# A change to a kernel

A Trainium2 kernel in raw Bass. Each change is traced through the code before it is run; then its result is given, and at the end why.

## The inputs

From the reference program:

~~~python
D_MODEL = 2048
BATCH = 1
SEQ = 512
DEPTH = 1
CHUNK = 64
N_PREV_CHUNKS = 8
BAND = (N_PREV_CHUNKS + 1) * CHUNK
ATTN_HEADS = 8
ATTN_HEAD_DIM = 128
ATTN_WIDTH = ATTN_HEADS * ATTN_HEAD_DIM
REL_CLIP = 128
SSM_WIDTH = D_MODEL // 2
SSM_GROUP = 16
SSM_GROUPS = SSM_WIDTH // SSM_GROUP
SSM_STATE = 64
DT_MIN = 0.001
DT_MAX = 0.1
IN_SPLITS = (ATTN_WIDTH, 2 * ATTN_WIDTH, 3 * ATTN_WIDTH, 3 * ATTN_WIDTH + SSM_WIDTH,
             3 * ATTN_WIDTH + SSM_WIDTH + D_MODEL)
IN_WIDTH = 3 * ATTN_WIDTH + SSM_WIDTH + 2 * D_MODEL
PEER_HEADS = 8
PEER_NKEYS = 128
PEER_EXPERTS = PEER_NKEYS * PEER_NKEYS
PEER_HALF = 128
PEER_QDIM = 2 * PEER_HALF
PEER_TOPK = 16
PEER_BLOCK = 128
PLE_DIM = 256
LN_EPS = 1e-5
kernel_name = "hybrid_chunk_attn_s5_peer_deepnorm"
~~~

The reference program's inputs, by name, type and shape:

~~~text
x: float32 [1, 512, 2048]
p: float32 [1, 1, 512, 256]
ln_in_g: float32 [2048]
ln_in_b: float32 [2048]
w_in: float32 [1, 2048, 8192]
attn_rel_bias: float32 [1, 8, 257]
ssm_lam_re: float32 [1, 64, 64]
ssm_lam_im: float32 [1, 64, 64]
ssm_log_dt: float32 [1, 64]
ssm_b_re: float32 [1, 64, 64, 16]
ssm_b_im: float32 [1, 64, 64, 16]
ssm_c_re: float32 [1, 64, 16, 64]
ssm_c_im: float32 [1, 64, 16, 64]
ssm_d: float32 [1, 64, 16]
w_ssm_glu: float32 [1, 1024, 1024]
w_attn_up: float32 [1, 1024, 2048]
w_ssm_up: float32 [1, 1024, 2048]
w_mix_out: float32 [1, 2048, 2048]
ln1_g: float32 [1, 2048]
ln1_b: float32 [1, 2048]
w_peer_q: float32 [1, 2048, 2048]
peer_sub_keys: float32 [1, 8, 2, 128, 128]
peer_u: float32 [1, 16384, 2048]
peer_v: float32 [1, 16384, 2048]
ple_w_in: float32 [1, 256, 2048]
ple_norm_g: float32 [1, 2048]
ple_w_gate: float32 [1, 2048, 2048]
ln2_g: float32 [1, 2048]
ln2_b: float32 [1, 2048]
~~~

## The kernel

This version passes the check below. Parts that the changes do not touch are left out, as marked.

~~~python
import concourse.bass as bass
import numpy as np
from concourse import mybir
F32 = mybir.dt.float32
F32R = mybir.dt.float32r
U32 = mybir.dt.uint32
ALU = mybir.AluOpType
ACT = mybir.ActivationFunctionType
AX = mybir.AxisListType
P = 128
S = 512
D = 2048
TT = S // P
DC = D // P
HEADS, DH = 8, 128
# ... lines 16 to 23 left out
RH, NK, TOPK = 8, 128, 16
EB = NK
SB = EB // 4
GATES_AT = 2
U_POOL = 16
V_RAWS = 3
TD = TT - 1
SD = TD * P
PAIRS = SB // 2
# ... lines 33 to 46 left out
PICKS = RH * TOPK
TURN_BANKS = 7
PLE_TURNS = (7, 11, 13, 14)
ROWS = 4
# ... lines 51 to 60 left out
N_GLU = 4
N_UP = 16
N_OUT, N_Q, N_GATE = 16, 16, 16
N_U, N_V = 128, 128
AT_GLU = N_IN
AT_UP = AT_GLU + N_GLU
AT_OUT = AT_UP + N_UP
AT_Q = AT_OUT + N_OUT
AT_GATE = AT_Q + N_Q
AT_U = AT_GATE + N_GATE
# ... lines 71 to 73 left out
BLK_UP = BLK_GLU + 2 * N_GLU
BLK_OUT = BLK_UP + 2 * N_UP
BLK_Q = BLK_OUT + N_OUT
BLK_GATE = BLK_Q + N_Q
BLK_U = BLK_GATE + N_GATE
BLK_V = BLK_U + N_U
U_DVE = N_U - U_POOL
EV_Q = BLK_OUT - BLK_GLU
EV_U = EV_Q + N_Q
# ... lines 83 to 96 stand in the diff
    if x < HEAD_STEPS + U_POOL:
        return x - HEAD_STEPS
    return TURN_U.stop + x - HEAD_STEPS - U_POOL
# ... lines 100 to 106 stand in the diff
ROUND = 1.5 * 2.0**23
PI_F32 = 3.1415925
def pair_of(q):
    return slice(2 * (q % 2), 2 * (q % 2) + 2)
def fact(n):
    return float(np.prod(np.arange(1, n + 1, dtype=np.float64)))
# ... lines 113 to 127 left out
def build_trunk(nc, x, p_t, vecs, weights, band_ext, lam_re, lam_im, log_dt, b_in, c_in, d_skip,
                keys_t, ple_w, out):
    kb = 1024
    base = 1152
    ring_at, a_at = base, base + 48 * kb
    c_at = a_at + 64 * kb
    k_at = c_at + 32 * kb
    w_at = k_at + 2 * kb
    def sb(name, shape, at, dt=F32):
        return nc.alloc_sbuf_tensor_at(name, shape, dt, offset=int(at))
    def w(name, shape, at_kb, dt=F32):
        return sb(name, shape, w_at + at_kb * kb, dt)
    raw = [sb(f"raw{i}", [P, SL], ring_at + 8 * kb * i) for i in range(2)]
    whi = [sb(f"whi{i}", [P, SL], ring_at + 16 * kb + 8 * kb * i, F32R) for i in range(2)]
    wlo = [sb(f"wlo{i}", [P, SL], ring_at + 32 * kb + 8 * kb * i, F32R) for i in range(2)]
    h0_hi = sb("h0_hi", [P, DC, S], a_at, F32R)
# ... lines 144 to 150 stand in the diff
    ident = sb("ident", [P, P], k_at)
    iota = sb("iota", [P, P], k_at + 512)
    stat = sb("stat", [P, TT, 4, 6], k_at + 1024)
    lev_t = sb("lev_t", [P, 2, QN], k_at + 1024)
    mv = sb("mv", [P, TT, 2], k_at + 1408)
    std = sb("std", [P, TT], k_at + 1440)
# ... lines 157 to 222 left out
    top_v = w("top_v", [P, TT, TOPK], 75)
    top_i = w("top_i", [P, TT, TOPK], 75.25, U32)
# ... lines 225 to 229 left out
    gates = [sb(f"gates{i}", [P, 2, S], c_at + (16 + 4 * i) * kb) for i in range(2)]
    b_ln_in = sb("b_ln_in", [P, D], c_at + 16 * kb)
    ln_g = sb("ln_g", [P, D], c_at)
    ln_b = sb("ln_b", [P, D], c_at + 8 * kb)
    pw_sb = sb("pw_sb", [P, 2, D], c_at + 16 * kb)
    emb_g = sb("emb_g", [P, D], c_at)
    keys = sb("keys", [P, 2 * RH, NK], c_at + 8 * kb)
    v_all = sb("v_all", [P, TT, 2 * RH, TOPK], c_at + 16 * kb)
    i_all = sb("i_all", [P, TT, 2 * RH, TOPK], c_at + 20 * kb)
    rest = sb("rest", [P, TT, NK], c_at + 24 * kb)
    sel_i = sb("sel_i", [P, TT, P], c_at + 26 * kb)
    sel_j = sb("sel_j", [P, TT, P], c_at + 28 * kb)
    sel_g = sb("sel_g", [P, TT, P], c_at + 30 * kb)
    cand = sb("cand", [P, TT, TOPK, TOPK], c_at)
    cand_rest = sb("cand_rest", [P, TT, TOPK * TOPK], c_at + 4 * kb)
    pos = sb("pos", [P, TT, PICKS], c_at + 24 * kb, U32)
    pos_a = sb("pos_a", [P, TT, PICKS], c_at, U32)
    pos_b = sb("pos_b", [P, TT, PICKS], c_at + 2 * kb, U32)
    pos_af = sb("pos_af", [P, TT, PICKS], c_at + 4 * kb)
    pos_bf = sb("pos_bf", [P, TT, PICKS], c_at + 6 * kb)
    eq_a = sb("eq_a", [P, TT, TOPK, TOPK], c_at + 8 * kb)
    eq_b = sb("eq_b", [P, TT, TOPK, TOPK], c_at + 12 * kb)
    place_f = sb("place_f", [P, TD, PICKS], c_at + 16 * kb)
# ... lines 253 to 258 stand in the diff
             [w("ew_hi10", [P, 4, SD], 24, F32R), w("ew_hi11", [P, 4, SD], 54, F32R)]]
    ew_lo = [[sb(f"ew_lo0{k}", [P, 4, SD], c_at + (6 + 12 * k) * kb, F32R) for k in range(2)],
             [w("ew_lo10", [P, 4, SD], 48, F32R), w("ew_lo11", [P, 4, SD], 60, F32R)]]
    ew = sb("ew", [P, 4, SD], c_at + 24 * kb)
    row = [sb("row0", [P, D], a_at + 56 * kb)] + [w(f"row{i}", [P, D], 8 * (i - 1)) for i in range(1, ROWS)]
    gate_s = [sb(f"gate_s{t}", [P, S], c_at + (8 + 2 * t) * kb) for t in range(TT)]
# ... lines 265 to 267 left out
    u_row = [w(f"u_row{i}", [P, D], at) for i, at in enumerate((24, 56, 64))]
    act_p = w("act_p", [P, PICKS], 75.5)
    pact_u = w("pact_u", [P, PICKS], 75, U32)
    part_u = w("part_u", [P, PICKS], 76.25, U32)
    expert_u = sb("expert_u", [P, PICKS], k_at + 512, U32)
    gate_p, gate_c = sel_g[:, TD, :], sel_g[:, T_PART, :]
    w_c = w("w_c", [P, PICKS], 38)
# ... lines 275 to 295 left out
    y_attn_d = dram("y_attn_d", [HEADS, P, S])
# ... lines 297 to 301 left out
    act_d = dram("act_d", [SB, P, 4, SD])
    gates_d = dram("gates_d", [SB, P, 4, SD])
    v_rows_d = dram("v_rows_d", [SB, 4, P, 4, 512])
    band_d = dram("band_d", [HEADS, P, 2 * P])
    y_d = dram("y_d", [P, CB_G, NC])
    sem = {}
    def sm(name):
        sem[name] = nc.alloc_semaphore(name)
        return sem[name]
# ... lines 311 to 339 left out
    tile_done, out_added, gate_read, gate_used = sm("tile_done"), sm("out_added"), sm("gate_read"), sm("gate_used")
    ple_landed, ln1_landed, pw_done, pw_evac = sm("ple_landed"), sm("ln1_landed"), sm("pw_done"), sm("pw_evac")
# ... lines 342 to 350 left out
    branch_made = sm("branch_made")
    rows_laid, tables_made = sm("rows_laid"), sm("tables_made")
    act_landed, row_used = sm("act_landed"), sm("row_used")
    row_landed = [sm(f"row_landed{i}") for i in range(ROWS)]
    part_used = sm("part_used")
    part_landed = [sm(f"part_landed{i}") for i in range(ROWS)]
# ... lines 357 to 371 stand in the diff
        else:
            others = [u for u in range(TT) if u not in POOL_TILES[first]]
            engine.wait_ge(h_ready, TT * first - pool_count(first) + others.index(t) + 1)
    block = nc.Block()
    with block:
        def lay_rows(queue, sbn, c):
            queue.dma_start(v_rows_d[bass.ds(sbn, 1), :, :, c, :].rearrange("a i p n -> p (a i) n"),
                            weights[bass.ds(AT_V + 4 * sbn + c, 1), :, :].rearrange("a p (i n) -> (a p) i n", i=4)
                            ).then_inc(rows_laid, 16)
# ... lines 381 to 385 left out
        def _(sp):
            def store_rows(tile, n, stored):
                for b in range(4):
                    sp.dma_start(u_rows_d[n * P:(n + 1) * P, 512 * b:512 * (b + 1)].rearrange("(e j) x -> j e x", e=4),
                                 tile[32 * b:32 * (b + 1), :, :, :].rearrange("j e c i -> j e (c i)")
                                 ).then_inc(stored, 16)
            def table_step(x):
                if x > 0:
                    sp.wait_ge(tr_made, 2 * x)
                if x < STEPS:
                    for h in range(2):
# ... lines 397 to 403 stand in the diff
                             ).then_inc(raw_landed[slot], 16)
            sp.dma_start(prm[:, 0, :], lam_re).then_inc(prm_landed, 16)
            sp.dma_start(prm[:, 1, :], lam_im).then_inc(prm_landed, 16)
            for r in range(2):
                sp.dma_start(prm[ST * r:ST * (r + 1), 2, :], log_dt[r].partition_broadcast(ST)
                             ).then_inc(prm_landed, 16)
# ... lines 410 to 420 left out
            sp.dma_start(band_d, bass.AP(band_ext.tensor, 127, [[384, HEADS], [-1, P], [1, 2 * P]])
                         ).then_inc(band_laid, 16)
            sp.wait_ge(band_laid, 16)
            for i in range(HEADS):
                sp.wait_ge(ef_made, i + 1)
                sp.dma_start(c_s[:, :, :, :], c_in[bass.ds(i, 1)].rearrange("a p r q c -> (a p) r q c")
# ... lines 427 to 434 stand in the diff
                        sp.dma_start(band[:, 0:192], bias[:, 0:192]).then_inc(band_landed, 16)
                        sp.dma_start(band[64:P, 192:256], bias[64:P, 192:256]).then_inc(band_landed, 16)
                    if b == 2:
                        sp.wait_ge(u_stored, 16 * (i + 1))
                        for s in range(LC):
                            sp.dma_start(u_sc[GCH * s:GCH * (s + 1), :, :],
# ... lines 441 to 453 left out
                    if b in STEP_AT:
# ... lines 455 to 458 left out
                        if step >= 0:
                            table_step(step)
            def row(j):
                return vecs[j:j + 1, :].rearrange("a d -> (a d)").partition_broadcast(P)
            load_slab(AT_GLU + 2, 0)
            sp.wait_ge(pv_done, HEADS + 1)
            sp.wait_ge(ya_stored, 16 * (HEADS - 1))
            sp.dma_start(ya_land[:, 0:HEADS - 1, :], y_attn_d[0:HEADS - 1].rearrange("h p n -> p h n")).then_inc(ya_landed, 16)
            load_slab(AT_GLU + 3, 1)
            for q in range(-2, UP_STEPS - 2):
                load_slab(AT_UP + 2 + q, q % 2)
                if q >= 0:
                    table_step(HEAD_STEPS + q)
            def load_wide(at, i):
                sp.wait_ge(lo_made, 2 * (at + i) + 1)
                sp.dma_start(raw[i % 2][:, :].rearrange("p (s n) -> p s n", s=4),
                             weights[at + i // 4 * 4:at + i // 4 * 4 + 4, :, i % 4 * 512:(i % 4 + 1) * 512
                                     ].rearrange("s p n -> p s n")).then_inc(raw_landed[i % 2], 16)
            for i in range(3):
                load_wide(AT_OUT, i)
                table_step(HEAD_STEPS + UP_STEPS - 2 + i)
            sp.wait_ge(merged, DC + 1)
            sp.dma_start(b_ln_in[:, :], row(1)).then_inc(ln_in_landed, 16)
# ... lines 482 to 497 stand in the diff
                wait_tile(sp, 1, t)
            sp.wait_ge(pw_evac, 16)
            sp.dma_start(emb_g[:, :], row(4)).then_inc(emb_g_landed, 16)
            sp.dma_start(keys[:, :, :], keys_t).then_inc(keys_landed, 16)
            sp.dma_start(h_td_d, res[:, TD, :]).then_inc(h_td_stored, 16)
            with sp.Fori(AT_Q // 2 + 1, AT_GATE // 2) as j:
                for s in range(2):
                    load_slab(2 * j + s, s)
            for i in range(2):
                load_wide(AT_GATE, i)
            sp.wait_ge(zeros_made, 1)
            for j in range(N_GATE // 2):
                for s in range(2):
                    if j < N_GATE // 2 - 1:
                        load_wide(AT_GATE, 2 + 2 * j + s)
# ... lines 513 to 518 left out
            for e in range(2, U_POOL + 2):
# ... lines 520 to 525 left out
            def load_unit(e, landed):
                sp.wait_ge(dve_lo_made, e - 2 - U_POOL + 1)
                sp.dma_start(raw[e % 2][:, :], weights[bass.ds(AT_U + e, 1), :, :].rearrange("a p n -> (a p) n")
                             ).then_inc(landed, 16)
            for e in range(U_POOL + 2, N_U + 1):
                load_unit(e, raw_landed[e % 2])
                if e - 2 in TURN_U:
                    store_rows(u_tout[e % 2], e - 2, tab_stored[e % 2])
# ... lines 534 to 551 left out
            for t in range(TD):
                sp.wait_ge(gate_placed[t], 16 * PICKS)
# ... lines 554 to 564 left out
            def expert_pair(J, more, follows):
                for m in range(2, 10 if follows else 8):
                    load_expert_slab(J + m // 8, m % 8)
                    if more and m in AUX_AT:
# ... lines 569 to 571 left out
                    if m == 4 and not follows:
                        sp.wait_ge(row_used, PICKS - ROWS + 2)
                        sp.dma_start(ln2_g[:, :], row(5)).then_inc(ln2_landed, 16)
                        sp.dma_start(ln2_b[:, :], row(6)).then_inc(ln2_landed, 16)
# ... lines 576 to 581 left out
            for nth, t in enumerate(LN2_ORDER):
                for half, at in enumerate((slice(0, D),) if nth < TD else (slice(0, HALF), slice(HALF, D))):
# ... lines 584 to 588 left out
        def _(pool):
# ... lines 590 to 593 left out
                      allow_small_or_imprecise_dtypes=True)
            pool.drain()
            pool.affine_select(out=ident[:, :], in_=ident[:, :], compare_op=ALU.not_equal, fill=1.0, base=0,
                               pattern=[[-1, P]], channel_multiplier=1).then_inc(ident_made, 1)
            pool.sem_inc(lo_made, 3)
            for counter, credits in ((evac, 2), (mt_turned, 2), (mt_used, 2), (v_added, V_EACH), (blk_done, 1),
# ... lines 600 to 606 stand in the diff
                pool.tensor_scalar(prm[:, 19, :], a, scalar, None, op0)
                pool.drain()
                pool.tensor_tensor(out_, prm[:, 19, :], b, op1)
            def series(acc, y, y2, coeffs, last):
                pool.tensor_scalar(acc, y2, coeffs[0], None, ALU.mult)
                for c in coeffs[1:-1]:
# ... lines 613 to 618 left out
            reg = {n: prm[:, j, :] for j, n in enumerate(names)}
# ... lines 620 to 679 left out
            def low_parts(first, end):
                with pool.Fori(first, end) as j:
                    for slot in range(2):
                        low_part(j, slot)
            low_parts(2, (AT_U + U_POOL) // 2)
            places_d = gates_d.rearrange("a p b t -> (a p b t)").unsqueeze(1)
            pool.wait_ge(places_made, 1)
            pool.wait_ge(zeros_laid, 16 * SB)
            def scatter(n):
# ... lines 689 to 697 stand in the diff
                    pool.wait_ge(u_used, k - U_ROWS + 1)
                pool.indirect_dma_start(out=u_row[k % U_ROWS][:, :], out_offset=None, in_=u_rows_d,
                                        in_offset=bass.IndirectOffsetOnAxis(ap=expert_u[:, k:k + 1], axis=0)
                                        ).then_inc(u_row_landed[k % U_ROWS], 16)
# ... lines 702 to 709 stand in the diff
                for n in range(scatters_before(k), scatters_before(k + 1) if k + 1 < PICKS else TD * PICKS):
                    scatter(n)
            experts_d = v_rows_d.rearrange("a i p c n -> (a i p) (c n)")
            parts = weights.rearrange("a p (i n) -> (a p i) n", n=512)
            cells_d = act_d.rearrange("a p b t -> (a p b t)").unsqueeze(1)
            def gather_act(k):
                pool.indirect_dma_start(out=w_c[:, k:k + 1], out_offset=None, in_=cells_d,
                                        in_offset=bass.IndirectOffsetOnAxis(ap=pact_u[:, k:k + 1], axis=0)
                                        ).then_inc(act_landed, 16)
            def gather_row(k):
                pool.indirect_dma_start(out=row[k % ROWS][:, :], out_offset=None, in_=experts_d,
                                        in_offset=bass.IndirectOffsetOnAxis(ap=expert_u[:, k:k + 1], axis=0)
                                        ).then_inc(row_landed[k % ROWS], 16)
            def gather_part(k):
                pool.indirect_dma_start(out=part_row[k % ROWS][:, :], out_offset=None, in_=parts,
                                        in_offset=bass.IndirectOffsetOnAxis(ap=part_u[:, k:k + 1], axis=0)
                                        ).then_inc(part_landed[k % ROWS], 16)
            pool.wait_ge(rows_laid, 16 * N_V)
            pool.wait_ge(u_used, PICKS)
# ... lines 729 to 734 left out
            for k in range(PICKS):
# ... lines 736 to 742 left out
                if k + 8 < PICKS:
# ... lines 744 to 747 left out
        def _(act):
            copy = ACT.Copy
            def normalise(tiles, first, t, nth=None):
                act.wait_ge(rstd_ready, TT * first + (t if nth is None else nth) + 1)
                act.activation(tiles[:, t, :], tiles[:, t, :], ACT.Identity, bias=shift[:, t:t + 1],
                               scale=rstd[:, t:t + 1]).then_inc(xn_ready, 1)
            def std_of(first, t, nth=None):
                act.wait_ge(var_ready, TT * first + (t if nth is None else nth) + 1)
# ... lines 756 to 797 left out
            def head(i, begins, ends=False):
# ... lines 799 to 817 left out
                def exps(t):
                    n = (t + 1) * P
                    act.wait_ge(max_made, TT * i + t + 2)
                    act.activation(prob[:, t, 0:n], prob[:, t, 0:n], ACT.Exp, bias=neg_max[:, t:t + 1],
                                   accum_out=row_sum[:, t:t + 1]).then_inc(exp_made, 1)
# ... lines 823 to 904 left out
                if ends:
                    act.activation(ya_land[:, HEADS - 1, :], ps_y[:, :], copy).then_inc(branch_made, 1)
# ... lines 907 to 911 left out
            with act.Fori(1, HEADS - 1) as i:
                head(i, False)
            head(HEADS - 1, False, True)
            act.wait_ge(g_stored[0], 16 * (2 * HEADS + 1))
            act.wait_ge(g_stored[1], 16 * (2 * HEADS + 1))
            act.wait_ge(branch_made, 2 * HEADS)
# ... lines 918 to 921 left out
            def next_hi(at, j, s, used_sem, used):
                slot = (s + 1) % 2
                act.wait_ge(raw_landed[slot], 16 * (at // 2 + j + 1 + s))
                act.wait_ge(used_sem, used)
                for half in range(2):
                    part = slice(half * HALF, (half + 1) * HALF)
                    act.activation(whi[slot][:, part], raw[slot][:, part], copy).then_inc(hi_made, 1)
            for j in range(N_GLU // 2):
                for s in range(2):
# ... lines 931 to 937 stand in the diff
                        act.activation(glu_s[half][:, :], ps_p[half][:, :], ACT.Sigmoid).then_inc(evac, 1)
                if j == 0:
                    attention_hi()
            def load_gates(d, k):
                for h in range(2):
                    act.dma_start(gates[k][:, h, :], gate_d[bass.ds(d + DC * h, 1)].rearrange("a p n -> (a p) n")
# ... lines 944 to 949 left out
                    next_hi(AT_UP, j, s, blk_done, BLK_UP + 2 * d)
                    act.wait_ge(merged, d + 1)
                    if not (last and s == 1):
                        load_gates(d + 1, (s + 1) % 2)
                    act.wait_ge(gates_landed[s], 32 * (j + 1))
                    act.activation(gates[s][:, :, :], gates[s][:, :, :], ACT.Sigmoid).then_inc(sig_made, 1)
# ... lines 956 to 969 stand in the diff
                        if more is not None:
                            more(o)
            for s in range(2):
                next_hi(AT_OUT, 0, s, blk_done, BLK_OUT + s)
                act.wait_ge(h0_stored, 16 * TT)
                for t in (2 * s, 2 * s + 1):
                    act.dma_start(res[:, t, :], h0_d[t]).then_inc(res_landed[s], 16)
            with act.Fori(1, N_OUT // 2) as j:
                for s in range(2):
                    next_hi(AT_OUT, j, s, blk_done, BLK_OUT + 2 * j + s)
# ... lines 980 to 991 left out
            for q in range(2, 16):
                embedding_out(q)
                if q in PLE_TURNS:
                    turned_hi(PLE_TURNS.index(q))
            def squares(o):
                act.drain()
# ... lines 998 to 1005 stand in the diff
                act.wait_ge(blk_done, BLK_GATE + 4 * g + 4)
                for t in range(TT):
                    act.wait_ge(gate_used, 4 * g + t + 1)
# ... lines 1009 to 1016 stand in the diff
            def expert_hi(slot, landed):
                act.wait_ge(raw_landed[slot], 16 * landed)
                for half in range(2):
                    part = slice(half * HALF, (half + 1) * HALF)
                    act.activation(whi[slot][:, part], raw[slot][:, part], copy).then_inc(hi_made, 1)
            def experts(j, lays):
                for s in range(4):
                    e = 4 * j + s
# ... lines 1025 to 1031 stand in the diff
                    act.activation(act_o[s % 2][:, :], ps_u[s % 2][:, 0:SD], ACT.Gelu_apprx_tanh).then_inc(evac, 1)
                    act.drain()
                    act.dma_start(act_d[bass.ds(j, 1), :, s, :].rearrange("a p t -> (a p) t"),
                                  act_o[s % 2][:, :]).then_inc(act_stored[s % 2], 16)
            with act.Fori(0, GATES_AT - 1) as j:
                experts(j, True)
            act.wait_ge(picks_made, 1)
            act.activation(sel_g[:, :, :], sel_g[:, :, :], ACT.Exp).then_inc(exps_made, 1)
            with act.Fori(GATES_AT - 1, U_LAYS) as j:
                experts(j, True)
            with act.Fori(U_LAYS, SB) as j:
                experts(j, False)
            act.wait_ge(u_used, PICKS)
# ... lines 1045 to 1069 left out
            for nth, t in enumerate(LN2_ORDER[1:]):
                std_of(2, t, nth + 1)
        @block.tensor
        def _(pe):
            def block_of(bank, slot, n, rhs_hi, rhs_lo, chunk_ready=None, by_dve=None):
                if by_dve is not None:
                    pe.wait_ge(dve_lo_made, by_dve + 1)
                for half in range(2):
                    if by_dve is None:
                        pe.wait_ge(lo_made, 2 * n + half + 4)
                    for c in range(8 * half, 8 * half + 8):
                        cols = slice(c * P, (c + 1) * P)
                        if chunk_ready is not None:
# ... lines 1083 to 1099 left out
            def merged_ready(c):
                if c == 0:
                    pe.wait_ge(merged, DC - 2 + 1)
                elif c >= DC - 2:
                    pe.wait_ge(merged, c + 2)
            def wide_group(at, g, banks, left_hi, left_lo, ready=None, by_tile=False):
                for i in range(4):
# ... lines 1107 to 1119 left out
                    else:
                        for c in range(4):
                            if ready is not None:
# ... lines 1123 to 1235 left out
            with pe.Fori(1, HEADS - 1) as i:
                head(i, False, True)
            head(HEADS - 1, False, False)
            def two_blocks(n, slot, blk, rhs, pieces=False):
                for half in range(2):
# ... lines 1241 to 1245 left out
                    for n_th, c in enumerate(GLU_ORDER if pieces else range(WC)):
# ... lines 1247 to 1254 left out
            with pe.Fori(0, N_GLU // 2) as j:
# ... lines 1256 to 1258 left out
            with pe.Fori(0, DC // 2) as j:
                for s in range(2):
                    two_blocks(AT_UP + 2 * j + s, s, BLK_UP + 4 * j + 2 * s, [(ya_hi, ya_lo), (y2_hi, y2_lo)])
            for g in range(4):
                pe.wait_ge(out_added, 4 * g + 4)
                if g == 1:
                    pe.wait_ge(evac, EV_Q + 2)
                wide_group(AT_OUT, g, out_banks[g % 2], lambda t, k: m_hi[:, k, t * P:(t + 1) * P],
                           lambda t, k: m_lo[:, k, t * P:(t + 1) * P], merged_ready if g == 0 else None, g == 3)
            pe.wait_ge(out_added, 8 + 12)
# ... lines 1269 to 1291 left out
            with pe.Fori(0, DC // 2 - 1) as j:
# ... lines 1293 to 1300 left out
            with pe.Fori(0, 2) as j:
                for z in range(2):
                    g = 2 * j + z
                    pe.wait_ge(gate_read, 4 * g + 4)
                    if z == 1:
                        pe.wait_ge(mt_used, N_Q + 2)
                    wide_group(AT_GATE, g, gate_banks[z], lambda t, k: h1_hi[:, t, k, :], lambda t, k: h1_lo[:, t, k, :])
            pe.wait_ge(gate_read, 8 + 12)
            def experts(j, by_dve):
                for s in range(4):
                    e = 4 * j + s
                    pe.wait_ge(evac, EV_U + e + 1)
                    block_of(beside(ps_u[s % 2], TD), s % 2, AT_U + e, lambda c: tokens(h1_hi, c, TD),
                             lambda c: tokens(h1_lo, c, TD), None, e - U_POOL if by_dve else None)
            with pe.Fori(0, U_POOL // 4) as j:
                experts(j, False)
            with pe.Fori(U_POOL // 4, SB) as j:
# ... lines 1318 to 1352 left out
            with pe.Fori(1, PAIRS // 2 - 1) as j:
# ... lines 1354 to 1358 left out
        def _(dve):
# ... lines 1360 to 1367 left out
            def scale(first, t, nth=None):
                dve.wait_ge(std_ready, TT * first + (t if nth is None else nth) + 1)
# ... lines 1370 to 1373 left out
            def gain(tiles, g, first, t, nth=None):
                dve.wait_ge(xn_ready, TT * (first - 1) + (t if nth is None else nth) + 1)
# ... lines 1376 to 1391 left out
            def ts(o, a, s0, s1, op0, op1=None):
                return dve.tensor_scalar(o, a, s0, s1, op0, op1) if op1 is not None else dve.tensor_scalar(o, a, s0, s1, op0)
# ... lines 1394 to 1460 left out
                by = [pow_up[:, ri, :, lo:lo + 1].to_broadcast([P, QN, n]) for ri in range(2)]
                ta, tb = (in_map[:, 0, z, 0:QN * n].rearrange("p (q n) -> p q n", n=n) for z in range(2))
                cmul(dve, pow_up[:, 0, :, lo + 1:lo + n + 1], pow_up[:, 1, :, lo + 1:lo + n + 1],
                     [pow_up[:, ri, :, 1:n + 1] for ri in range(2)], by, ta, tb)
            dve.sem_inc(pow_made, 1)
            for m in range(LC + 1):
# ... lines 1467 to 1477 stand in the diff
                    if not begins or r >= 3:
                        turn_slab(7 * i + r - 3)
                dve.wait_ge(pv_done, i + 1)
                sl = bass.ds(CB_Q * i, CB_Q)
                dve.tensor_copy(pow_up_s[:, :, :, :], pow_up[:, :, sl, :])
                dve.tensor_copy(pow_dn_s[:, :, :, :], pow_dn[:, :, sl, :])
# ... lines 1484 to 1507 left out
                dve.wait_ge(k_zeroed, 33)
                dve.tensor_copy(k_tab[:, :, :], ps_x[0:2 * GCH, :].rearrange("p (q n) -> p q n", q=CB_Q))
                for r in range(2):
                    dve.drain()
                    last = tt(k_tab[:, :, 0:GCH], k_tab[:, :, 0:GCH], d_diag[:, :, r, :], ALU.add)
                last.then_inc(k_made, 1)
# ... lines 1514 to 1519 stand in the diff
                    n = NC - 2**k
                    src = h_st[:, :, :, 1:1 + n]
                    ta, tb = (z[:, 0:512].rearrange("p (r q n) -> p r q n", r=2, q=CB_Q)[:, :, :, 0:n]
                              for z in (t1, t2))
                    a_re, a_im = (lev_s[:, ri, :, k:k + 1].unsqueeze(1).to_broadcast([P, 2, CB_Q, n])
                                  for ri in range(2))
                    tt(ta, src, a_re, ALU.mult)
                    tt(tb, src, a_im, ALU.mult)
                    dve.drain()
                    tt(ta[:, 0], ta[:, 0], tb[:, 1], ALU.subtract)
# ... lines 1530 to 1537 stand in the diff
                    dve.memset(h_pair[rows, :, :, 1 - r, :], 0.0)
                    last = dve.tensor_copy(h_pair[rows, :, :, r, :], h_st[rows, :, :, 0:NC])
                last.then_inc(scanned, 1)
                dve.drain()
                dve.wait_ge(band_landed, 32 * (i + 1))
                def bias_and_max(t):
# ... lines 1544 to 1561 left out
                    dve.tensor_scalar(prob[:, t, 0:n], prob[:, t, 0:n], row_rec[:, t:t + 1], None,
                                      ALU.mult).then_inc(prob_made, 1)
                bias_and_max(0)
                bias_and_max(1)
                divide(0)
                divide(1)
# ... lines 1568 to 1576 stand in the diff
                mixer_head(i, False)
            dve.wait_ge(y_done, HEADS)
            for n_th, c in enumerate(GLU_ORDER):
                if c == 5:
                    dve.wait_ge(y_landed, 128 * HEADS)
                elif c in (1, 2):
                    dve.wait_ge(g_stored[c - 1], 16 * (2 * HEADS + 1))
                elif c == 6:
                    dve.wait_ge(branch_made, 2 * HEADS - 1)
# ... lines 1586 to 1597 left out
            for j in range(WC // 2):
                if j == 2:
                    attention_lo()
                for s in range(2):
                    m = 2 * j + s
                    dve.wait_ge(evac, m + 3)
                    at = bass.ds(m, 1)
                    y3 = glu_y[:, :].unsqueeze(1)
                    tt(y3, y_ssm[:, at, :], glu_s[s][:, :].unsqueeze(1), ALU.mult)
# ... lines 1607 to 1613 stand in the diff
                    dve.wait_ge(blk_done, BLK_UP + 2 * d + 1)
                    tt(up_a[:, :], ps_p[0][:, :], gates[s][:, 0, :], ALU.mult).then_inc(evac, 1)
                    dve.wait_ge(blk_done, BLK_UP + 2 * d + 2)
                    tt(up_s[:, :], ps_p[1][:, :], gates[s][:, 1, :], ALU.mult).then_inc(evac, 1)
                    dve.drain()
                    tt(up_m[:, :], up_a[:, :], up_s[:, :], ALU.add)
# ... lines 1620 to 1626 stand in the diff
                dve.wait_ge(res_landed[t // 2], 32)
                bias(res, b_ln_in, t)
            dve.drain()
            def out_tile(g, t):
                part = res[:, t, 512 * g:512 * (g + 1)]
# ... lines 1632 to 1639 stand in the diff
                dve.drain()
                for t in range(TT):
                    quarter(res, t, g)
            for t in range(TT):
                if t < TD:
                    dve.wait_ge(tile_done, t + 1)
                else:
                    dve.wait_ge(blk_done, BLK_OUT + N_OUT)
# ... lines 1648 to 1654 left out
                if t == 2:
                    dve.wait_ge(ln1_landed, 32)
                    gain(res, ln_g, 1, 0)
            bias(res, ln_b, 0)
            scale(1, TD)
            for t in range(1, TT):
                gain(res, ln_g, 1, t)
                bias(res, ln_b, t)
            turned_lo()
            def top16(src, other, vals, idx, tiles, after=None):
# ... lines 1665 to 1671 left out
                if after is not None:
# ... lines 1673 to 1680 left out
            def best_keys(first, end):
                with dve.Fori(first, end) as j:
# ... lines 1683 to 1714 left out
            def head_picks(j, embed):
                wide = [P, TT, TOPK, TOPK]
# ... lines 1717 to 1728 left out
                at = bass.ds(j * TOPK, TOPK)
                tt(sel_g[:, :, at], top_v[:, :, :], top_v[:, :, 0:1].to_broadcast([P, TT, TOPK]), ALU.subtract)
# ... lines 1731 to 1735 left out
            with dve.Fori(1, RH // 2) as g:
# ... lines 1737 to 1747 left out
            with dve.Fori(0, RH) as j:
                at, one, two = bass.ds(j * TOPK, TOPK), bass.ds(2 * j, 1), bass.ds(2 * j + 1, 1)
                wide = [P, TT, TOPK, TOPK]
                for t in range(TT):
                    for eq, of in ((eq_a, pos_af), (eq_b, pos_bf)):
                        tt(eq[:, t, :, :], iota[:, 0:TOPK].unsqueeze(1).to_broadcast([P, TOPK, TOPK]),
                           of[:, t, at].unsqueeze(2).to_broadcast([P, TOPK, TOPK]), ALU.is_equal)
# ... lines 1755 to 1762 left out
            g4 = sel_g[:, :, :].rearrange("p t (r k) -> p (t r) k", k=TOPK)
# ... lines 1764 to 1767 left out
            tt(g4, g4, gate_rec[:, :].unsqueeze(2).to_broadcast([P, TT * RH, TOPK]), ALU.mult)
# ... lines 1769 to 1776 left out
            dve.scalar_tensor_tensor(place_f[:, :, :], sel_j[:, 0:TD, :], 4.0, pos_bf[:, 0:TD, :], ALU.mult, ALU.add)
            dve.drain()
            dve.scalar_tensor_tensor(place_f[:, :, :], pos_af[:, 0:TD, :], float(4 * P), place_f[:, :, :], ALU.mult,
                                     ALU.add)
            dve.drain()
            dve.scalar_tensor_tensor(part_f[:, :], pos_af[:, T_PART, :], float(3 * 4 * P), place_f[:, T_PART, :],
# ... lines 1783 to 1785 left out
            for t in range(TD):
                dve.tensor_scalar(place_f[:, t, :], place_f[:, t, :], float(SD), lane[:, t:t + 1], ALU.mult, ALU.add)
            dve.drain()
            dve.tensor_copy(place_u[:, :, :], place_f[:, :, :]).then_inc(places_made, 1)
# ... lines 1790 to 1813 left out
            def turn_unit(e):
                n = (e - U_POOL) // 2
                dve.wait_ge(raw_landed[e % 2], 16 * ((AT_U + e) // 2 + 1))
                if n > 0:
                    dve.wait_ge(tab_stored[e % 2], 64 * n)
                dve.transpose(out=u_tout[e % 2][:, :, :, :].rearrange("p e c i -> p c e i"),
                              in_=raw[e % 2][:, :].rearrange("p (c e j) -> p c e j", c=DC, e=4))
            def dot(k):
# ... lines 1822 to 1833 stand in the diff
            for k in range(dots, PICKS):
                dot(k)
            dve.drain()
            low_part(0, 0)
            for q in range(4):
                first_weights(q)
# ... lines 1840 to 1847 left out
            def add_row():
                k = len(rows_added)
                if k == PICKS:
# ... lines 1851 to 1853 left out
                dve.scalar_tensor_tensor(res[:, TD, :], row[k % ROWS][:, :], act_p[:, k:k + 1], res[:, TD, :],
                                         ALU.mult, ALU.add).then_inc(row_used, 1)
                rows_added.append(k)
            def add_part():
                k = len(parts_added)
                if k == PICKS:
# ... lines 1860 to 1950 left out
            add_both(PICKS - len(rows_added))
# ... lines 1952 to 1999 left out
def _slabs(i):
    order = [b for h in range(HEADS)
             for b in (24 + h, h, 8 + h, 16 + h, 32 + 4 * h, 33 + 4 * h, 34 + 4 * h, 35 + 4 * h)]
    parts = [_blocks(i["w_in"][0], DC)[order].reshape(N_IN, P, SL)]
    glu = _blocks(i["w_ssm_glu"][0], WC).reshape(N_GLU, 2, P, HALF).transpose(0, 2, 1, 3)
    parts.append(glu.reshape(N_GLU, P, SL))
# ... lines 2006 to 2010 left out
    parts.append(i["peer_v"][0].reshape(SB, 4, P, 4, 512).transpose(0, 3, 2, 1, 4).reshape(N_V, P, SL))
# ... lines 2012 to 2014 left out
def kernel(**inputs):
# ... lines 2016 to 2020 left out
    c_c = np.stack([i["ssm_c_re"][0], i["ssm_c_im"][0]]).reshape(2, HEADS, CB_Q, 2, GCH, ST)
    names = ("ln_in_g", "ln_in_b", "ln1_g", "ln1_b", "ple_norm_g", "ln2_g", "ln2_b")
    arrays = {
# ... lines 2024 to 2032 left out
        "c_in": c_c.transpose(1, 3, 5, 0, 2, 4).reshape(HEADS, P, 2, CB_Q, GCH),
# ... lines 2034 to 2044 left out
~~~

## The check

Each version is built for the chip and then run in the instruction-level simulator with its race detector on. The run must end, and the outputs must be finite and agree with the reference within bounds. A version can fail by a data race, a semaphore race, a deadlock, NaN or inf, wrong values, a read of memory that it has not written, or a refusal by the build. The simulator fills memory that was never written with NaN and refuses most reads of bytes that still belong to an earlier tile.

## Change 1, to the kernel above

~~~diff
--- before.py
+++ after.py
@@ -83,14 +83,19 @@
 RAW_V = AT_V // 2
 HI_LATE = 2 * (AT_U + U_POOL)
 HEAD_STEPS = 7 * HEADS - 3
-UP_STEPS, OUT_STEPS = 16, 12
+UP_STEPS, OUT_STEPS = 16, 9
 STEPS = HEAD_STEPS + UP_STEPS + OUT_STEPS
 TURN_U = range(U_POOL, N_U - STEPS + U_POOL)
 TURNED = [len([e for e in TURN_U if e % 2 == k]) for k in range(2)]
 STEP_AT = (0, 1, 2, 3, 5, 6, 7)
 U_ROWS = 3
-U_LAYS = SB - HEADS - N_GLU // 2 - (N_Q // 2 - 1) - N_GATE // 2
-FIRST_SCATTERS = 200
+HEAD_LAYS = 6
+GLU_LAYS_AT = HEAD_LAYS * HEADS // 4
+Q_LAYS_AT = GLU_LAYS_AT + N_GLU // 2
+GATE_LAYS_AT = Q_LAYS_AT + N_Q // 2
+U_LAYS_AT = GATE_LAYS_AT + N_GATE // 4
+U_LAYS = (SB - U_LAYS_AT) // 2
+FIRST_SCATTERS = 215
 def step_slab(x):
     if x < HEAD_STEPS:
         return N_U - HEAD_STEPS + x
@@ -100,7 +105,7 @@
 def scatters_before(k):
     return min(TD * PICKS, FIRST_SCATTERS + (3 * k + 1) // 2)
 def dot_slab(k):
-    return 67 + 4 * k // 7
+    return TURN_U.stop + 3 + 4 * k // 9
 TWO_PI_1 = 6.28125
 TWO_PI_2 = float(np.round((2 * np.pi - TWO_PI_1) * 2.0**19) / 2.0**19)
 TWO_PI_3 = float(2 * np.pi - TWO_PI_1 - TWO_PI_2)
@@ -144,7 +149,7 @@
     h0_lo = sb("h0_lo", [P, DC, S], a_at + 32 * kb, F32R)
     xt = sb("xt", [P, TT, D], c_at)
     tin = [sb(f"tin{h}", [P, HALF], c_at + 4 * h * kb) for h in range(2)]
-    tout = sb("tout", [P, 4, DC, 32], c_at + 8 * kb)
+    tout = [sb(f"tout{k}", [P, 4, DC, 32], c_at + at * kb) for k, at in enumerate((8, 24))]
     u_tout = [sb(f"u_tout{k}", [P, 4, DC, 32], c_at + 8 * k * kb) for k in range(2)]
     ya_land = w("ya_land", [P, WC, S], 40)
     y_ssm = sb("y_ssm", [P, WC, S], c_at + 16 * kb)
@@ -253,6 +258,8 @@
     place_u = sb("place_u", [P, TD, PICKS], c_at + 18 * kb, U32)
     part_f = sb("part_f", [P, PICKS], c_at + 20 * kb)
     expert_f = sb("expert_f", [P, PICKS], c_at + 20.5 * kb)
+    gate_all = sb("gate_all", [P, TD, PICKS], c_at + 21 * kb)
+    same = sb("same", [P, TD, PICKS], c_at + 22.5 * kb)
     act_in = [sb(f"act_in{k}", [P, 4, SD], a_at + (32 + 12 * k) * kb) for k in range(2)]
     gate_in = [sb(f"gate_in{k}", [P, 4, SD], a_at + (38 + 12 * k) * kb) for k in range(2)]
     ew_hi = [[sb(f"ew_hi0{k}", [P, 4, SD], c_at + 12 * k * kb, F32R) for k in range(2)],
@@ -357,15 +364,21 @@
     dve_lo_made = sm("dve_lo_made")
     v_landed = [sm(f"v_landed{i}") for i in range(V_RAWS)]
     tin_landed = [sm("tin_landed0"), sm("tin_landed1")]
-    tr_made, tout_stored = sm("tr_made"), sm("tout_stored")
+    tr_made = sm("tr_made")
+    tout_stored = [sm("tout_stored0"), sm("tout_stored1")]
     tab_stored = [sm("tab_stored0"), sm("tab_stored1")]
     ya_stored, ya_landed = sm("ya_stored"), sm("ya_landed")
     h_td_stored, h_tok_landed = sm("h_td_stored"), sm("h_tok_landed")
     u_row_landed = [sm(f"u_row_landed{i}") for i in range(U_ROWS)]
     u_used, acts_made = sm("u_used"), sm("acts_made")
+    gates_summed = sm("gates_summed")
     ew_mul, ew_hi_made = sm("ew_mul"), sm("ew_hi_made")
     def pool_count(first):
         return sum(len(POOL_TILES[n]) for n in range(first))
+    def turned_in(x):
+        q = x - HEAD_STEPS
+        return (0, x) if q < 0 else (1, q // 2) if q % 2 == 0 else (0, HEAD_STEPS + q // 2)
+    TOUTS = [HEAD_STEPS + (STEPS - HEAD_STEPS) // 2, (STEPS - HEAD_STEPS + 1) // 2]
     def wait_tile(engine, first, t):
         if t in POOL_TILES[first]:
             engine.wait_ge(pool_h_ready, pool_count(first) + POOL_TILES[first].index(t) + 1)
@@ -397,7 +410,8 @@
                         sp.dma_start(tin[h][:, :], weights[AT_U + step_slab(x), :, HALF * h:HALF * (h + 1)]
                                      ).then_inc(tin_landed[h], 16)
                 if x > 0:
-                    store_rows(tout, step_slab(x - 1), tout_stored)
+                    k = turned_in(x - 1)[0]
+                    store_rows(tout[k], step_slab(x - 1), tout_stored[k])
             def load_slab(n, slot):
                 sp.wait_ge(lo_made, 2 * n + 1)
                 sp.dma_start(raw[slot][:, :], weights[bass.ds(n, 1), :, :].rearrange("a p n -> (a p) n")
@@ -427,8 +441,8 @@
                              ).then_inc(c_landed, 16)
                 for b in range(8):
                     load_slab(8 * i + b + 2, b % 2)
-                    if b % 2 == 1:
-                        lay_rows(sp, i, b // 2)
+                    if b < HEAD_LAYS:
+                        lay_rows(sp, (HEAD_LAYS * i + b) // 4, (HEAD_LAYS * i + b) % 4)
                     if b == 1:
                         sp.wait_ge(max_made, TT * i + 1)
                         bias = band_d[bass.ds(i, 1)].rearrange("a p n -> (a p) n")
@@ -482,16 +496,16 @@
             for i in range(3, N_OUT - 4):
                 load_wide(AT_OUT, i)
                 table_step(HEAD_STEPS + UP_STEPS - 2 + i)
+            load_wide(AT_OUT, N_OUT - 4)
+            for k in range(2):
+                sp.wait_ge(tout_stored[k], 64 * TOUTS[k] + 64 * (1 - k))
+            sp.dma_start(ln_g[:, :], row(2)).then_inc(ln1_landed, 16)
+            sp.dma_start(ln_b[:, :], row(3)).then_inc(ln1_landed, 16)
             sp.wait_ge(h_ready, TT)
             sp.dma_start(pw_sb[:, :, :], ple_w).then_inc(ple_landed, 16)
             sp.dma_start(p_sb[:, :, :], p_t).then_inc(ple_landed, 16)
-            for i in range(N_OUT - 4, N_OUT):
+            for i in range(N_OUT - 3, N_OUT):
                 load_wide(AT_OUT, i)
-                if HEAD_STEPS + UP_STEPS - 2 + i <= STEPS:
-                    table_step(HEAD_STEPS + UP_STEPS - 2 + i)
-            sp.wait_ge(tout_stored, 64 * (STEPS + 1))
-            sp.dma_start(ln_g[:, :], row(2)).then_inc(ln1_landed, 16)
-            sp.dma_start(ln_b[:, :], row(3)).then_inc(ln1_landed, 16)
             for i in range(2):
                 load_slab(AT_Q + i, i)
             for t in (2, 3):
@@ -600,7 +614,7 @@
                                      (ef_made, 1), (max_made, 1), (pv_done, 1),
                                      (glu_made, 1), (merged, 1), (ew_made, 1), (v_done, 1), (g_stored[0], 16),
                                      (g_stored[1], 16), (k_stored, 16), (act_stored[0], 16), (act_stored[1], 16),
-                                     (tout_stored, 64), (out_added, 8),
+                                     (tout_stored[0], 64), (out_added, 8),
                                      (gate_read, 8), (gate_used, 4)):
                 pool.sem_inc(counter, credits)
             def scalar_then(out_, a, scalar, b, op0, op1):
@@ -689,9 +703,11 @@
                 k, t = n // TD, n % TD
                 if k % TOPK == 0 and k > 0:
                     pool.wait_ge(gate_placed[t], 16 * k)
+                if k >= TOPK and t == 0:
+                    pool.wait_ge(gates_summed, TD * (k - TOPK + 1))
                 pool.indirect_dma_start(out=places_d,
                                         out_offset=bass.IndirectOffsetOnAxis(ap=place_u[:, t, k:k + 1], axis=0),
-                                        in_=sel_g[:, t, k:k + 1], in_offset=None, compute_op=ALU.add
+                                        in_=(sel_g if k < TOPK else gate_all)[:, t, k:k + 1], in_offset=None
                                         ).then_inc(gate_placed[t], 16)
             def gather_u(k):
                 if k >= U_ROWS:
@@ -702,8 +718,8 @@
             for n in range(FIRST_SCATTERS):
                 scatter(n)
             pool.wait_ge(tables_made, 1)
-            pool.wait_ge(tout_stored, 64 * (STEPS + 1))
             for k in range(2):
+                pool.wait_ge(tout_stored[k], 64 * TOUTS[k] + 64 * (1 - k))
                 pool.wait_ge(tab_stored[k], 64 * TURNED[k])
             for k in range(PICKS):
                 gather_u(k)
@@ -931,7 +947,7 @@
                     m = 4 * j + 2 * s
                     next_hi(AT_GLU, j, s, blk_done, BLK_GLU + m)
                     for c in range(2):
-                        lay_rows(act, HEADS + j, 2 * s + c)
+                        lay_rows(act, GLU_LAYS_AT + j, 2 * s + c)
                     act.wait_ge(glu_made, m + 1)
                     for half in range(2):
                         act.wait_ge(blk_done, BLK_GLU + m + half + 1)
@@ -956,14 +972,13 @@
             with act.Fori(0, DC // 2 - 1) as j:
                 up_pair(j, False)
             up_pair(DC // 2 - 1, True)
-            def queries(start, end, more=None, lays=True):
+            def queries(start, end, more=None):
                 with act.Fori(start, end) as j:
                     for s in range(2):
                         o = 2 * j + s
                         next_hi(AT_Q, j, s, blk_done, BLK_Q + o)
-                        if lays:
-                            for c in range(2):
-                                lay_rows(act, HEADS + N_GLU // 2 + j, 2 * s + c)
+                        for c in range(2):
+                            lay_rows(act, Q_LAYS_AT + j, 2 * s + c)
                         act.wait_ge(blk_done, BLK_Q + o + 1)
                         act.wait_ge(mt_turned, o + 1)
                         act.activation(mt[s][:, :], ps_p[s][:, :], copy).then_inc(evac, 1)
@@ -998,8 +1013,7 @@
                 act.activation(junk[:, :], emb[:, :, :].rearrange("p t d -> p (t d)")[:, bass.ds(o * 1024, 1024)],
                                ACT.Square, accum_out=sq_sum[:, bass.ds(o, 1)]).then_inc(sq_made, 1)
             queries(0, DC // 4, squares)
-            queries(DC // 4, DC // 2 - 1)
-            queries(DC // 2 - 1, DC // 2, None, False)
+            queries(DC // 4, DC // 2)
             act.wait_ge(ms_ready, 1)
             act.activation(sq_tot[:, :], sq_tot[:, :], ACT.Sqrt).then_inc(rms_ready, 1)
             def gates_of(g):
@@ -1009,8 +1023,7 @@
                     act.activation(gate_s[t][:, :], gate_banks[g % 2][t][:, :], ACT.Sigmoid).then_inc(gate_read, 1)
             for o in range(N_GATE):
                 next_hi(AT_GATE, o // 2, o % 2, blk_done, BLK_GATE + o)
-                for c in range(2):
-                    lay_rows(act, HEADS + N_GLU // 2 + N_Q // 2 - 1 + o // 2, 2 * (o % 2) + c)
+                lay_rows(act, GATE_LAYS_AT + o // 4, o % 4)
                 if o % 4 == 0 and o > 0:
                     gates_of(o // 4 - 1)
             gates_of(3)
@@ -1025,7 +1038,8 @@
                     act.wait_ge(blk_done, BLK_U + e)
                     expert_hi((s + 1) % 2, AT_U // 2 + 2 * j + (s + 1) // 2 + 1)
                     if lays:
-                        lay_rows(act, j + SB - U_LAYS, s)
+                        for c in range(2):
+                            lay_rows(act, 2 * j + U_LAYS_AT + s // 2, 2 * (s % 2) + c)
                     act.wait_ge(blk_done, BLK_U + e + 1)
                     act.wait_ge(mt_turned, N_Q + 2)
                     act.wait_ge(act_stored[s % 2], 16 * (2 * j + s // 2) + 16)
@@ -1467,11 +1481,14 @@
                 dve.tensor_copy(pow_dn[:, :, :, LC - m:LC - m + 1], pow_up[:, :, :, m:m + 1])
             dve.drain()
             dve.wait_ge(bb_made, 1)
-            def turn_slab(x):
-                dve.wait_ge(tout_stored, 64 * x + 64)
+            def turn_slab(x, k=0, used=None):
+                if k == 0:
+                    dve.wait_ge(tout_stored[0], 64 * (x if used is None else used) + 64)
+                elif used > 0:
+                    dve.wait_ge(tout_stored[1], 64 * used)
                 for h in range(2):
                     dve.wait_ge(tin_landed[h], 16 * x + 16)
-                    dve.transpose(out=tout[:, :, 8 * h:8 * h + 8, :].rearrange("p e c i -> p c e i"),
+                    dve.transpose(out=tout[k][:, :, 8 * h:8 * h + 8, :].rearrange("p e c i -> p c e i"),
                                   in_=tin[h][:, :].rearrange("p (c e j) -> p c e j", c=8, e=4)).then_inc(tr_made, 1)
             def mixer_head(i, begins):
                 def slot(r):
@@ -1514,6 +1531,7 @@
                 dve.wait_ge(lev_made, 1)
                 dve.tensor_copy(lev_s[:, :, :, :], lev[:, :, sl, :])
                 slot(2)
+                slot(3)
                 dve.drain()
                 dve.wait_ge(h_filled, i + 1)
                 for k in range(6):
@@ -1530,8 +1548,6 @@
                     tt(ta[:, 1], ta[:, 1], tb[:, 0], ALU.add)
                     dve.drain()
                     tt(h_st[:, :, :, 1 + 2**k:], h_st[:, :, :, 1 + 2**k:], ta, ALU.add)
-                    if k == 2:
-                        slot(3)
                     dve.drain()
                 for r in range(2):
                     rows = slice(ST * r, ST * (r + 1))
@@ -1568,9 +1584,9 @@
                 slot(4)
                 bias_and_max(2)
                 bias_and_max(3)
+                slot(5)
                 divide(2)
                 divide(3)
-                slot(5)
                 slot(6)
             mixer_head(0, True)
             with dve.Fori(1, HEADS) as i:
@@ -1607,7 +1623,7 @@
                     dve.drain()
                     split(y3, y2_hi[:, at, :], y2_lo[:, at, :]).then_inc(glu_made, 1)
                     dve.drain()
-            with dve.Fori(0, DC // 2) as j:
+            for j in range(DC // 2):
                 for s in range(2):
                     d = 2 * j + s
                     dve.wait_ge(sig_made, d + 1)
@@ -1620,7 +1636,7 @@
                     dve.drain()
                     at = bass.ds(d, 1)
                     split(up_m[:, :].unsqueeze(1), m_hi[:, at, :], m_lo[:, at, :]).then_inc(merged, 1)
-                    turn_slab(HEAD_STEPS + d)
+                    turn_slab(HEAD_STEPS + d, *turned_in(HEAD_STEPS + d))
                     dve.drain()
             dve.wait_ge(ln_in_landed, 32)
             for t in range(TT):
@@ -1632,8 +1648,9 @@
                 dve.scalar_tensor_tensor(part, part, ALPHA, out_banks[g % 2][t][:, :], ALU.mult,
                                          ALU.add).then_inc(out_added, 1)
             for g in range(3):
-                for n in range(4):
-                    turn_slab(HEAD_STEPS + UP_STEPS + 4 * g + n)
+                for n in range(3):
+                    x = HEAD_STEPS + UP_STEPS + 3 * g + n
+                    turn_slab(x, *turned_in(x))
                 dve.wait_ge(blk_done, BLK_OUT + 4 * g + 4)
                 for t in range(TT):
                     out_tile(g, t)
@@ -1822,12 +1839,22 @@
                 dve.wait_ge(u_row_landed[k % U_ROWS], 16 * (k // U_ROWS + 1))
                 dve.scalar_tensor_tensor(u_row[k % U_ROWS][:, :], u_row[k % U_ROWS][:, :], 1.0, h_tok[:, :], ALU.mult,
                                          ALU.mult, accum_out=act_p[:, k:k + 1]).then_inc(u_used, 1)
+            def sum_gates(k):
+                n = k // TOPK * TOPK + TOPK
+                dve.drain()
+                for t in range(TD):
+                    dve.scalar_tensor_tensor(same[:, t, 0:n], place_f[:, t, 0:n], place_f[:, t, k:k + 1], sel_g[:, t, 0:n],
+                                             ALU.is_equal, ALU.mult, accum_out=gate_all[:, t, k:k + 1]
+                                             ).then_inc(gates_summed, 1)
             dve.wait_ge(h_tok_landed, 64)
-            dots = 0
+            dots, sums = 0, TOPK
             for e in range(U_POOL, N_U):
                 if e in TURN_U:
                     turn_unit(e)
                 low_part_of(e - U_POOL, e % 2, raw[e % 2])
+                while sums < min(PICKS, TOPK + 3 * (e - U_POOL + 1)):
+                    sum_gates(sums)
+                    sums += 1
                 while dots < PICKS and dot_slab(dots) <= e:
                     dot(dots)
                     dots += 1
~~~

### Trace

1. Hunks, in diff order.
 - Constants: `OUT_STEPS` 9, the lay offsets, `FIRST_SCATTERS` 215, `dot_slab`.
 - `tout` becomes two 8 KiB buffers at `c_at` + 8 and + 24 KiB; `gate_all` and `same` are new at + 21 and + 22.5 KiB.
 - `tout_stored` becomes two semaphores; `gates_summed` and `turned_in`/`TOUTS` are new.
 - SP: `table_step` stores from `tout[k]`, six lays per head, `ln_g`/`ln_b` loads moved ahead of `pw_sb`.
 - Pool: credit on `tout_stored[0]`; scatter writes plainly instead of adding; new waits.
 - ACT: lays redistributed over GLU, queries, gates and experts.
 - DVE: `turn_slab` arguments, slots 3 and 5 moved, up loop unrolled, three turns per output group, `sum_gates`.

2. Table coverage. `HEAD_STEPS` = 53 and `STEPS` = 53+16+9 = 78, so `TURN_U` = 16..65. `step_slab` gives 75..127 for x<53, 0..15 for x = 53..68, and 66..74 for x = 69..77. With 16..65 that is each of 128 slabs once.

3. Lays. SB = 32. Heads lay 6·8 = 48 (last: i=7, b=5, 47 → sbn 11, c 3). GLU starts at 12 (8 lays), queries at 14 (32), gates at 22 (16, last sbn 25), experts at 26. `U_LAYS` = 3, and j=2, s=3 gives 2·2+26+1 = 31 with c = 2, 3. The sum 48+8+32+16+24 = 128 meets `pool.wait_ge(rows_laid, 16 * N_V)`.

4. Which table steps does SP issue? The up loop gives 53..66, `range(3)` gives 67..69, `range(3, N_OUT - 4)` gives 70..78. At x = 78 nothing is loaded and the slab of x = 77 is stored, so none is missing.

5. Counts on the two `tout` semaphores. Head: k=0, wait 64x+64 with a 64 credit, so x stores are done. x=53: q=0, k=1, used 0, no wait. x=54: k=0, used 53, wait 3456, met once 53 stores and the credit are in. x=75: q=22, k=1, used 11, wait 704, reached when x=73 is stored. x=77: k=1, used 12. Totals: 53+12 = 65 and 13, so the final waits 64·65+64 and 64·13 match exactly. Each semaphore has one store group in flight, because the next turn into that buffer waits for the previous group.

6. Could SP and DVE lock in the output phase? `table_step(78)` at i=11 waits `tr_made` 156, the turn of x=77, which DVE makes at g=2 before its third `blk_done` wait. That needs output group 1, slabs 4..7, all loaded by i=7. `table_step(76)` at i=9 needs turn 75, again after group 1. `table_step(73)` at i=6 needs turn 72, after group 0. Slabs 13..15, now behind the `tout_stored` waits, serve only group 3. There is no cycle.

7. Bytes of `tout[1]`, `c_at`+24..32. `y_ssm` covers +16..32 and is read by `tt(y3, y_ssm[:, at, :], ...)` on DVE, with `dve.drain()` closing each GLU pass, before turn 53. `gates` and `b_ln_in` end at +24. `pw_sb` takes +16..32, and its load follows both `tout_stored` waits and `h_ready`. `ln_b` over `tout[0]` and `ln_g` over `tin` follow both `tout_stored` waits; a store of x implies its transposes read `tin`. Some SBUF names are in left-out lines.

8. Moved slots. Slot 3 now precedes `dve.wait_ge(h_filled, i + 1)`. Does SP's b=3 step need scan results? Formerly the slot sat inside the scan at k=2, and scan passes 0 to 2 increment nothing, so no new wait can close on them. Slot 5 now precedes `divide(2)` and `divide(3)`, which increment `prob_made`. Its `tin` comes from SP at b=6, behind `load_slab`, which needs the low part of slab 8i+6 and hence PE's use of slab 8i+4. Whether PE puts that block behind the transposes of `prob` 2 and 3 is in left-out lines. This stays an open risk, not a finding.

9. Up loop unrolled. `turned_in` needs a Python integer and d now is one; heads call `turn_slab` with a register but keep k=0 and used=None. SP's head loop is `for i in range(HEADS)`, so its x is an integer too.

10. Plain scatter values. Within a head, the 16 picks of a token name distinct places. `sum_gates(k)` takes n = k//16·16+16 columns, so `gate_all[t,k]` sums the gates of every pick up to that head whose place equals that of k. At k%16 == 0 Pool waits `gate_placed[t]` ≥ 16k, the full count of all earlier writes of that tile, so the later head's cumulative sum lands last. `place_f` is (place)·384+lane, below 32·128·4·384 = 6,291,456, hence exact in fp32, and the equality is sound. Columns 0..15 of `gate_all` are never read, since k<16 takes `sel_g`.

11. Is a `gate_all` column written before its scatter? `sum_gates(k)` leaves `gates_summed` at 3(k−15); the wait at t=0 is 3(k−15). It covers t=1, 2, which follow in Pool order. For k=16 that is 3, for k=127 336.

12. Does Pool's longer first run stall DVE? n=214 is k=71, t=1, needing 168 increments. DVE reaches `sum_gates(71)` at e=34 (16+57 = 73). All sums end at e=53 (16+114 = 130). The first dot is at e = 69, after the last turned slab 65, which SP stores on its e=67 trip. Dot 127 is at 69+56 = 125. Before e=69 the shown DVE loop waits on nothing Pool does after its scatters begin. Gather k's later scatters need only sums already made, and n saturates at 384 before k=127.

13. Bytes and legality of the sums. `gate_all` is 3·128·4 = 1536 B, +21..22.5; `same` +22.5..24; `expert_f` ends at +21. `i_all` (+20..24) belongs to key selection, finished before `places_made`. `ew_lo01` (+18..24) comes later and already covers `place_u`, which the same scatters read; SP waits `gate_placed[t]` in full, and ACT waits `u_used` 128. `place_f` shares bytes with `ew_hi01` (+12..18) and its last read is at e=53, before the dots. The instruction has the form of `dot`: SBUF fp32 inputs, a [P,1] scalar and an accumulator output. The Trainium skill's Vector page says a same-engine read after write needs ordering; `dve.drain()` opens each `sum_gates`, which also separates successive writes of `same`.

14. Duplicate indices inside one scatter: the Trainium skill's DMA page requires unique destination indices within one DMA. Each scatter sends one element per partition, and the lane term makes the 128 indices distinct. Different t name different tokens.

15. Weighing. No fault follows from the printed lines. The riskiest new access is the plain scatter from `gate_all`, closed by `pool.wait_ge(gates_summed, TD * (k - TOPK + 1))` and by the `gate_placed[t]` wait. What remains is slot 5 against unseen PE order (a hang) and unseen SBUF names at `c_at`+21..32 (a race). The forecast is a pass.

Verdict before the run: it passes the check (chance of passing: 79 in 100).

### Result

The version passed the check. It also gave the right result on a Trainium2 chip.

## Why change 1 passed

A near version failed with a data race:

~~~text
RaceCondition: Single-core race (core 0)
WRITE(same_176) without proper synchronization with prior op WRITE(same_176) which is DVE instruction #1799, but this WRITE is only synchronized with DVE instructions through #1793.
[cut]
~~~

From that version to this one:

~~~diff
--- before.py
+++ after.py
@@ -260,5 +260,5 @@
     expert_f = sb("expert_f", [P, PICKS], c_at + 20.5 * kb)
     gate_all = sb("gate_all", [P, TD, PICKS], c_at + 21 * kb)
-    same = sb("same", [P, PICKS], c_at + 22.5 * kb)
+    same = sb("same", [P, TD, PICKS], c_at + 22.5 * kb)
     act_in = [sb(f"act_in{k}", [P, 4, SD], a_at + (32 + 12 * k) * kb) for k in range(2)]
     gate_in = [sb(f"gate_in{k}", [P, 4, SD], a_at + (38 + 12 * k) * kb) for k in range(2)]
@@ -1842,6 +1842,7 @@
             def sum_gates(k):
                 n = k // TOPK * TOPK + TOPK
+                dve.drain()
                 for t in range(TD):
-                    dve.scalar_tensor_tensor(same[:, 0:n], place_f[:, t, 0:n], place_f[:, t, k:k + 1], sel_g[:, t, 0:n],
+                    dve.scalar_tensor_tensor(same[:, t, 0:n], place_f[:, t, 0:n], place_f[:, t, k:k + 1], sel_g[:, t, 0:n],
                                              ALU.is_equal, ALU.mult, accum_out=gate_all[:, t, k:k + 1]
                                              ).then_inc(gates_summed, 1)
~~~

The easiest place to break is the scratch output of `sum_gates`. Each call issues three `scalar_tensor_tensor` instructions in a row on DVE, and the loop makes up to three calls per slab. `same` is never read afterwards; only `accum_out` into `gate_all` is wanted.

Two lines order its writes. `same` has a plane per token tile, `same[:, t, 0:n]`, so the three writes of one call touch disjoint bytes. `dve.drain()` at the head of each call orders them after the previous call's writes to the same planes.

The near version had one plane, `same[:, 0:n]`, and no drain in `sum_gates`. Its message is WRITE against WRITE on `same_176`, the later one ordered with DVE only through #1793 while the earlier is #1799. The pair is not named: likely two neighbouring tiles of one call, or two calls. The two differing places cover both cases.

The rule comes from the message: overlapping DVE writes need explicit synchronization even in program order. The Trainium skill's VectorE page measures only read-after-write there. Whether the near version's unread writes would harm a chip was not run.

The values hold because Pool waits `gates_summed` before each plain scatter past the first head, and `gate_placed[t]` in full between heads.

The trace in hindsight. The forecast was right. Steps 10 to 13 decided it: sums are complete before their scatter, later heads land last, and the bytes are free.

Step 13 is false in two places. It gives `dot` a [P,1] scalar, but the scalar of `dot` is the immediate `1.0`; only `sum_gates` joins the [P,1] scalar `place_f[:, t, k:k + 1]` to an accumulator output. It also says that the drain "also separates successive writes of `same`". Within one call three writes follow one another with no drain; the `t` plane of `same[:, t, 0:n]` separates them, and the drain separates calls only. Step 15 then named `gate_all` as the riskiest access and missed this one.

The counts of steps 2 to 6 and 10 to 13 recount correctly.

Step 8 rested on left-out PE order, and step 7 partly on left-out SBUF names. The simulator run settles both doubts for the checker: no hang, no race. The chip run also ended with the right result.

To carry over. When a change adds back-to-back VectorE instructions with a discarded main output, check that scratch too: each rewrite needs its own bytes, or a wait that covers the last write or an explicit drain since it, even if nothing reads it.
